# A change to a kernel

A Trainium2 kernel in Tile. Each change is traced through the code before it is run; then its result is given, and at the end why.

## The inputs

From the reference program:

~~~python
D_MODEL = 2048
BATCH = 1
SEQ = 256
DEPTH = 2
N_A_LAYERS = DEPTH // 2
N_B_LAYERS = DEPTH - N_A_LAYERS
EPS = 1e-6
GLA_HEADS = 4
GLA_KEY_DIM = D_MODEL // 2
GLA_VAL_DIM = D_MODEL
GLA_HEAD_K = GLA_KEY_DIM // GLA_HEADS
GLA_HEAD_V = GLA_VAL_DIM // GLA_HEADS
GLA_GATE_RANK = 16
GLA_GATE_NORMALIZER = 16.0
GLA_CHUNK = 64
MOBA_HEADS = 16
MOBA_HEAD_DIM = D_MODEL // MOBA_HEADS
MOBA_BLOCK = 256
MOBA_TOPK = 3
MOBA_Q_CHUNK = 32
REL_BUCKETS = 32
REL_MAX_DISTANCE = 128
FFN_HIDDEN = ((8 * D_MODEL // 3 + 255) // 256) * 256
CONV_WIDTH = 3
kernel_name = "yoco_gla_moba_convffn_t5bias"
_drawn_inputs = setup_inputs
def setup_inputs(seed: int = 0) -> dict:
    key = jax.random.key(seed)
    ks = jax.random.split(key, 21)
    f32 = jnp.float32
    def nrm(k, shape, scale):
        return jax.random.normal(k, shape, f32) * scale
    def gain(k, shape):
        return 1.0 + 0.02 * jax.random.normal(k, shape, f32)
    D, KD, VD, R = D_MODEL, GLA_KEY_DIM, GLA_VAL_DIM, GLA_GATE_RANK
    HD = MOBA_HEADS * MOBA_HEAD_DIM
    F = FFN_HIDDEN
    return {
        "x": nrm(ks[0], (BATCH, SEQ, D), 1.0),
        "gla_norm": gain(ks[1], (N_A_LAYERS, D)),
        "gla_w_in": nrm(ks[2], (N_A_LAYERS, D, 2 * KD + 2 * VD), D ** -0.5),
        "gla_gk_w1": nrm(ks[3], (N_A_LAYERS, D, R), D ** -0.5),
        "gla_gk_w2": nrm(ks[4], (N_A_LAYERS, R, KD), R ** -0.5),
        "gla_gk_b": nrm(ks[5], (N_A_LAYERS, KD), 0.1),
        "gla_o_norm": gain(ks[6], (N_A_LAYERS, GLA_HEAD_V)),
        "gla_w_out": nrm(ks[7], (N_A_LAYERS, VD, D), VD ** -0.5),
        "kv_norm": gain(ks[8], (D,)),
        "kv_w": nrm(ks[9], (D, 2 * HD), D ** -0.5),
        "k_norm_w": gain(ks[10], (MOBA_HEAD_DIM,)),
        "moba_norm": gain(ks[11], (N_B_LAYERS, D)),
        "moba_w_q": nrm(ks[12], (N_B_LAYERS, D, HD), D ** -0.5),
        "moba_q_norm": gain(ks[13], (N_B_LAYERS, MOBA_HEAD_DIM)),
        "moba_w_out": nrm(ks[14], (N_B_LAYERS, HD, D), HD ** -0.5),
        "rel_bias": nrm(ks[15], (REL_BUCKETS, MOBA_HEADS), 0.2),
        "ffn_norm": gain(ks[16], (DEPTH, D)),
        "ffn_w_up": nrm(ks[17], (DEPTH, D, 2 * F), D ** -0.5),
        "ffn_conv_w": nrm(ks[18], (DEPTH, CONV_WIDTH, 2 * F), CONV_WIDTH ** -0.5),
        "ffn_conv_b": nrm(ks[19], (DEPTH, 2 * F), 0.02),
        "ffn_w_down": nrm(ks[20], (DEPTH, F, D), F ** -0.5),
    }
def setup_inputs(seed=0):
    import zlib
    import numpy as np
    out = dict(_drawn_inputs(seed))
    spreads = {}
    factors = {'gla_o_norm': 4.389,
     'kv_norm': 8.0,
     'k_norm_w': 8.0,
     'moba_norm': 8.0,
     'moba_q_norm': 8.0,
     'ffn_norm': 3.051,
     'ffn_conv_b': 3.02,
     'rel_bias': 3.101}
    for name, (base, spread) in spreads.items():
        noise = np.random.default_rng([zlib.crc32(name.encode()), seed]).standard_normal(out[name].shape)
        drawn = base * np.exp(spread * noise) if base else spread * noise
        out[name] = __import__('jax').numpy.asarray(drawn.astype(out[name].dtype))
    for name, factor in factors.items():
        out[name] = (out[name] * factor).astype(out[name].dtype)
    return out
~~~

## The kernel

This version passes the check below. Parts that the changes do not touch are left out, as marked.

~~~python
import math
from contextlib import ExitStack
import concourse.bass as bass
import concourse.tile as tile
from concourse import mybir
from concourse._compat import with_exitstack
F32 = mybir.dt.float32
F32R = mybir.dt.float32r
I32 = mybir.dt.int32
AF = mybir.ActivationFunctionType
OP = mybir.AluOpType
AX = mybir.AxisListType
PSUM = bass.MemoryType.PSUM
DRAM = bass.MemoryType.DRAM
D = 2048
S = 256
KT = D // 128
NP = KT // 2
# ... lines 19 to 23 left out
F = 5632
FT = F // 128
EPS = 1e-6
NEG = -3.0e38
C_GN, C_KVN, C_MN, C_FN, C_ON, C_KN, C_QN, C_CW = 0, 16, 32, 48, 80, 84, 85, 86
C_CB = C_CW + 2 * 3 * 2 * FT
NC_COLS = C_CB + 2 * 2 * FT
# ... lines 31 to 40 stand in the diff
        self.nc, self.raw, self.parts = nc, raw, parts
        self.chunks, self.halves = [], []
        self.tiles, self.split = {}, {}
        self.n_dma = self.n_split = 0
        self.cuts, self.lead = {}, {}
        self.sums, self.slot = {}, None
    def add(self, w, g, cols):
        for c0 in range(0, cols, 2048):
            n = min(2048, cols - c0)
            for o in range(0, n, 1024):
                self.halves.append((len(self.chunks), o, "plain"))
            self.chunks.append((w, g, c0, n))
    def add_quads(self, w, g, order):
        for i, (_, seven) in enumerate(order):
            c = len(self.chunks)
            self.halves += ([(c, 0, "b11"), (c, 1024, "wide"), (c, 0, "t13"), (c, 0, "t24")] if seven else
                            [(c, 0, "wide"), (c, 1024, "wide")])
            self.chunks.append((w, g, 2048 * i, 2048))
    def _dma(self, upto):
        while self.n_dma < min(upto, len(self.chunks)):
            w, g, c0, n = self.chunks[self.n_dma]
            t = self.raw.tile([128, 2048], F32, name="wraw")
            for a, b in self.cuts.get(self.n_dma, ((0, n),)):
                rows = w[g, 128 * c0:128 * (c0 + n)].rearrange("(p c) -> p c", p=128)
                self.nc.sync.dma_start(t[:, a:b], rows[:, a:b])
# ... lines 66 to 69 left out
    def _sums(self, c):
        V, src = self.nc.vector, self.tiles[c]
# ... lines 72 to 75 left out
        self.sums[c] = {"t13": t13, "t24": t24}
    def prefetch(self, i):
        nc = self.nc
        while self.n_split < len(self.halves):
# ... lines 80 to 84 left out
            for c_, _, kind_ in self.halves[n:n + 3]:
                if kind_ == "b11" and c_ not in self.sums:
                    self._dma(c_ + 1)
                    self._sums(c_)
            src = self.sums[c][kind] if kind in ("t13", "t24") else self.tiles[c][:, o:o + 1024]
            if kind == "b11":
                src = src[:, :512]
# ... lines 92 to 96 left out
            for a, b in ((0, 512), (512, 1024)) if n == 0 else ((0, src.shape[1]),):
                nc.scalar.copy(hi[:, a:b], src[:, a:b])
                nc.vector.tensor_sub(lo[:, a:b], src[:, a:b], hi[:, a:b].bitcast(F32))
            self.split[n] = (hi, lo)
            self.n_split += 1
            if kind == "t24":
                del self.sums[c]
            if kind == "wide" and o == 1024 or kind == "plain" and (
                    self.n_split == len(self.halves) or self.halves[self.n_split][0] != c):
                del self.tiles[c]
                self._dma(c + 4)
    def get(self, i):
# ... lines 109 to 115 stand in the diff
    keep = ctx.enter_context(tc.tile_pool(name="keep", bufs=1))
    big = ctx.enter_context(tc.tile_pool(name="big", bufs=34))
    raw = ctx.enter_context(tc.tile_pool(name="raw", bufs=3))
    parts = ctx.enter_context(tc.tile_pool(name="parts", bufs=3))
    tmp = ctx.enter_context(tc.tile_pool(name="tmp", bufs=6))
    small = ctx.enter_context(tc.tile_pool(name="small", bufs=2))
    acc_ps = ctx.enter_context(tc.tile_pool(name="acc_ps", bufs=3, space=PSUM))
    mis_ps = ctx.enter_context(tc.tile_pool(name="mis_ps", bufs=2, space=PSUM))
    dram = ctx.enter_context(tc.tile_pool(name="dram", bufs=1, space=DRAM))
    def slot(shape, dt, name):
        return big.tile(shape, dt, name=name, tag="slot")
    def temp(name, shape=(128, 2, S), dt=F32):
        return tmp.tile(list(shape), dt, name=name, tag="temp")
# ... lines 129 to 155 stand in the diff
    def load_x(p):
        for i in range(2) if p == 0 else (slice(0, 2),):
            nc.sync.dma_start(h[p][:, i], xT[p].rearrange("a (b c) -> a b c", b=2)[:, i])
    ws.cuts = {0: ((0, 512), (512, 1024), (1024, 1536), (1536, 2048)), 1: ((0, 1024), (1024, 2048))}
    for p, at in ((0, (0, 0)), (1, (0, 512)), (2, (0, 1024)), (3, (1, 0)), (4, (1, 1024)), (5, (2, 0)), (6, (2, 0)),
                  (7, (3, 0))):
        ws.lead.setdefault(at, []).append(lambda p=p: load_x(p))
    w1f = slot([128, KT, 16], F32, "w1f")
    w2s = slot([17, KD], F32, "w2s")
    def load_rest():
        nc.sync.dma_start(w1f.rearrange("a b c -> a (b c)"), w1p)
# ... lines 167 to 193 stand in the diff
        y = temp("rs_y", shape)
        A.activation(y, m, AF.Ln)
        A.activation(y, y, AF.Exp, scale=-0.5)
        u = temp("rs_u", shape)
        A.activation(u, y, AF.Square)
        V.tensor_mul(u, u, m)
        V.tensor_scalar(u, u, -0.5, 1.5, op0=OP.mult, op1=OP.add)
        V.tensor_mul(dst, y, u)
    def spread_sum(ps, sq):
        halves_ = temp("sum_parts", dt=F32R)
# ... lines 204 to 219 stand in the diff
        later.append((cur[0] + steps, job))
    def step():
        due = [job for at, job in later if at <= cur[0]]
        later[:] = [(at, job) for at, job in later if at > cur[0]]
        for job in due:
            job()
        halves_ = ws.get(cur[0])
        cur[0] += 1
        return halves_
    def gemm(xs, kts):
        ps = acc_ps.tile([128, 2, 512], F32, name="acc")
        for q0 in range(0, kts, 4):
            hi, lo = step()
            order = [(k, b) for k in range(4) for b in range(2)]
            for k, b in sorted(order, key=lambda kb: kb[1]) if q0 == kts - 4 else order:
                kt = q0 + k
                x = xs(kt)
                c = k * 256 + b * 128
                T.matmul(ps[:, b, :], hi[:, c:c + 128], x, start=kt == 0, stop=False)
                T.matmul(ps[:, b, :S], lo[:, c:c + 128], x[:, :S], start=False, stop=kt == kts - 1)
        ws.prefetch(cur[0])
        return ps
    def gemm_tok(xs):
        ps = acc_ps.tile([128, 2, 512], F32, name="acc")
        for q0 in range(0, KT, 2):
            hi, lo = step()
            for k in range(2):
                kt = q0 + k
                x = xs(kt)
                wh, wl = hi[:, k * 512:(k + 1) * 512], lo[:, k * 512:(k + 1) * 512]
                for t in range(2):
                    xh, xl = x[:, 128 * t:128 * t + 128], x[:, S + 128 * t:S + 128 * t + 128]
                    T.matmul(ps[:, t, :], xh, wh, start=kt == 0, stop=False)
                    T.matmul(ps[:, t, :], xh, wl, start=False, stop=False)
                    T.matmul(ps[:, t, :], xl, wh, start=False, stop=kt == KT - 1)
        ws.prefetch(cur[0])
        return ps
    def rows(xs):
        return lambda kt: xs[kt // 2][:, kt % 2, :]
    def both(ps, name):
        t = temp(name)
        A.copy(t, ps[:, :, S:])
        V.tensor_add(t, t, ps[:, :, :S])
# ... lines 263 to 299 stand in the diff
        A.activation(v[1], ps[:, 1, :], AF.Copy, scale=r1)
    def mix(out_, v, n, ph, pl, p1):
        vh, vl = v[0][:, 0, n:n + 128], v[0][:, 1, n:n + 128]
        T.matmul(out_, vh, ph, start=True, stop=False)
        T.matmul(out_, vh, pl, start=False, stop=False)
        T.matmul(out_, vl, ph, start=False, stop=False)
        T.matmul(out_[:, 128:], v[1][:, n:n + 128], p1, start=False, stop=True)
# ... lines 307 to 320 left out
    def gate_rank():
        zps = bank("z", (128, 512))
        for kt in range(KT):
            T.matmul(zps, w1s[kt // 8][:, kt % 8, :], xs(kt), start=kt == 0, stop=kt == KT - 1)
# ... lines 325 to 361 left out
        ps = gemm_tok(xs)
        after((10, 3, 0, 0)[hd], lambda hd=hd, ps=ps: v_out(vg[hd], ps, nrm))
# ... lines 364 to 368 left out
    for hd in range(GH):
        ps = gemm(xs, KT)
        rstd = nrm.rstd
# ... lines 372 to 380 left out
        A.activation(eb, b, AF.Exp, scale=-1.0)
# ... lines 382 to 397 left out
    def gla_scores(hd):
        ke, qk = kie[hd], qq[hd]
        sp = bank("sT", (128, 384))
        jobs = [(0, 64, lambda a: ke[:, a, 0, 0, :], 0), (64, 128, lambda a: ke[:, a, 0, 1, :], 64),
                (128, 256, lambda a: qk[:, a, 384:512], 256),
                (256, 320, lambda a: ke[:, a, 1, 0, :], 128), (320, 384, lambda a: ke[:, a, 1, 1, :], 192)]
        for c0, c1, lhs, q0 in jobs:
            for a in range(2):
                T.matmul(sp[:, c0:c1], lhs(a), qk[:, a, q0:q0 + c1 - c0], start=a == 0, stop=a == 1)
        at = att[:, hd % 2, :]
        for c0 in (0, 256):
# ... lines 409 to 411 left out
    def gla_values(hd):
        at, v = att[:, hd % 2, :], vg[hd]
        o = slot([128, 4, S], F32, "o")
        sq = slot([128, 4, S], F32, "osq")
        for c in range(2):
            op = bank("oT", (128, 2, S))
            for i in range(2):
                n = (2 * c + i) * 128
                mix(op[:, i, :], v, n, attr[:, hd % 2, 0], attr[:, hd % 2, 1], at[:, 256:384])
            A.copy(o[:, 2 * c:2 * c + 2, :], op)
            A.activation(sq[:, 2 * c:2 * c + 2, :], op, AF.Square)
        V.tensor_add(sq[:, 0:2, :], sq[:, 0:2, :], sq[:, 2:4, :])
        V.tensor_add(sq[:, 0, :], sq[:, 0, :], sq[:, 1, :])
        heads[hd]["o"], heads[hd]["sq"] = o, sq
    def gla_norm(hd):
        sq = heads[hd].pop("sq")
        rp = bank("sum_o", (128, S))
        spread_sum(rp, sq[:, 0, :])
        r = rstd_o[:, hd, :]
        rsqrt(r, rp, 1.0 / HV, (128, S))
        heads[hd]["r"] = r
    for hd in range(GH):
        ps = gemm(xs, KT)
        q = both(ps, "q")
        V.scalar_tensor_tensor(q, q, 1.0 / 16.0, bc(rstd), op0=OP.mult, op1=OP.mult)
        eb = temp("eb")
        A.activation(eb, bcum[hd], AF.Exp)
        qk = qq[hd]
        V.tensor_mul(qk[:, :, :S], q, eb)
        A.copy(qk[:, :, 256:320], qk[:, :, 128:192])
# ... lines 442 to 448 stand in the diff
            g = both(ps, "g")
            V.tensor_mul(g, g, bc(rstd))
            A.activation(g, g, AF.Silu)
            V.tensor_mul(g, g, bc(heads[hd]["r"]))
            for i in range(2):
                V.scalar_tensor_tensor(g[:, i, :], heads[hd]["o"][:, 2 * c + i, :], col(C_ON + 2 * c + i),
# ... lines 455 to 487 stand in the diff
        for j in range(FT):
            ps = gemm(xs, KT)
            t = both(ps, "up")
            V.tensor_mul(t, t, bc(nrm.rstd))
            au = temp("au")
            for i in range(2):
                n = i * FT + j
                A.activation(au[:, i, :], t[:, i, :], AF.Identity, bias=col(cb + n),
                             scale=col(cw + 2 * 2 * FT + n))
                V.scalar_tensor_tensor(au[:, i, 1:], t[:, i, :S - 1], col(cw + 2 * FT + n), au[:, i, 1:],
                                       op0=OP.mult, op1=OP.add)
                V.scalar_tensor_tensor(au[:, i, 2:], t[:, i, :S - 2], col(cw + n), au[:, i, 2:],
                                       op0=OP.mult, op1=OP.add)
            A.activation(au[:, 0, :], au[:, 0, :], AF.Silu)
            V.tensor_mul(au[:, 0, :], au[:, 0, :], au[:, 1, :])
            if j % 2 == 0:
                hid.append(slot([128, 2, 2 * S], F32R, "hid"))
# ... lines 505 to 522 stand in the diff
            for k, seven in order:
                for n in ((1, 5, 7, 6, 4, 3, 2) if seven else (2, 3, 4, 8, 2, 3, 4, 8)):
                    left[n] += 3
            begun = set()
            def prod(n, x, w, f):
                hi, lo = (t[:, 512 * f:512 * f + 512] for t in w)
                if n not in p:
                    two = acc_ps.tile([128, 2, 512], F32, name="acc")
                    p.update({n: two[:, 0], {1: 6, 5: 7}[n]: two[:, 1]})
                for xp, wp in ((x[0], hi), (x[0], lo), (x[1], hi)):
                    left[n] -= 1
# ... lines 534 to 540 stand in the diff
            last = max(i for i, (k, seven) in enumerate(order) if seven)
            for i, (k, seven) in enumerate(order):
                for job in todo.get(i, ()):
                    job()
                if seven:
                    prod(1, part(k, 0, 0), step(), 0)
                    w = step()
                    prod(3, comb(k, 3), w, 0)
                    prod(2, part(k, 1, 0), w, 1)
                    w = step()
                    prod(5, comb(k, 0), w, 0)
                    prod(7, comb(k, 2), w, 1)
                    w = step()
                    prod(6, comb(k, 1), w, 0)
                    prod(4, part(k, 1, 1), w, 1)
# ... lines 556 to 657 stand in the diff
        oh = slot([32, 384], F32, "oh")
        rl = small.tile([32, MH], F32, name="rl", bufs=1)
        nc.gpsimd.dma_start(oh, onehot)
        nc.gpsimd.dma_start(rl, rel)
        bp = bank("biasrow", (MH, 384))
        T.matmul(bp, rl, oh, start=True, stop=True)
        brow = temp("brow", (MH, 384))
        A.copy(brow, bp)
        V.memset(brow[:, 0:127], NEG)
        bscr = dram.tile([MH, 384], F32, name="bscr")
        nc.gpsimd.dma_start(bscr, brow)
        for g in range(4):
            t = slot([128, 4, S], F32, "bias")
            s = bscr[:]
            nc.gpsimd.dma_start(t, bass.AP(tensor=s.tensor, offset=s.offset + 4 * g * 384,
                                           ap=[[1, 128], [384, 4], [1, S]]))
            bias.append(t)
# ... lines 675 to 681 stand in the diff
        V.tensor_reduce(ss, sq.rearrange("p t (h d) -> p (t h) d", d=128), axis=AX.X, op=OP.add)
        V.tensor_scalar(ss, ss, 1.0 / 128, EPS, op0=OP.mult, op1=OP.add)
        rr = small.tile([128, 8], F32, name="rr")
        nc.gpsimd.tensor_tensor(rr, ss, mhalf, op=OP.pow)
# ... lines 686 to 688 left out
    def features(t_, c, f, scale, c0):
        tp = bank("tr", (128, 2, S))
        for i in range(2):
            for t in range(2):
                T.transpose(tp[:, i, 128 * t:128 * t + 128],
                            t_[:, t, (2 * c + i) * 128:(2 * c + i + 1) * 128], ident)
        whole, halves_ = f[0][:, 2 * c:2 * c + 2, :], f[1][c]
        A.activation(whole, tp[:, :, :128], AF.Copy, scale=scale)
        hi, lo = halves_[:, :, 0, :], halves_[:, :, 1, :]
        A.activation(hi, tp[:, :, c0:], AF.Copy, scale=scale)
        V.scalar_tensor_tensor(lo, tp[:, :, c0:], scale, hi.bitcast(F32), op0=OP.mult, op1=OP.subtract)
    qf, kf, ox = [], [], []
    pts = [None] * MH
    p0s, p1s = [], []
    def softmax(hd):
        (q0, q1), (k0, k1) = qf[hd // 4], kf[hd // 4]
        q1, k1 = q1[hd // 2 % 2][:, hd % 2], k1[hd // 2 % 2][:, hd % 2]
        sp = bank("s", (128, 384))
        T.matmul(sp[:, 0:128], q0[:, hd % 4, :], k0[:, hd % 4, :], start=True, stop=True)
        for i, (a, b) in enumerate(((0, 0), (0, 1), (1, 0))):
            T.matmul(sp[:, 128:384], q1[:, a, :], k1[:, b, :], start=i == 0, stop=i == 2)
        s = temp("s", (128, 384))
        st = small.tile([128, 4], F32, name="st")
        bt = bias[hd // 4][:, hd % 4, :]
        for t, (c0, c1) in enumerate(((0, 128), (128, 384))):
            n = c1 - c0
            rev = bass.AP(tensor=bt.tensor, offset=bt.offset + n - 1, ap=[bt.ap[0], [-1, n]])
            V.tensor_tensor_reduce(s[:, c0:c1], sp[:, c0:c1], rev, -1.0, 3.0e38, OP.add, OP.min,
                                   st[:, t:t + 1])
            A.activation(s[:, c0:c1], s[:, c0:c1], AF.Exp, bias=st[:, t:t + 1], scale=-1.0,
                         accum_out=st[:, 2 + t:3 + t])
        V.reciprocal(st[:, 2:4], st[:, 2:4])
        for t, (c0, c1) in enumerate(((0, 128), (128, 384))):
            V.tensor_scalar(s[:, c0:c1], s[:, c0:c1], st[:, 2 + t:3 + t], None, op0=OP.mult)
        pts[hd] = s
    def turn(hd):
        s = pts[hd]
        tp = bank("pT", (128, 384))
        for c in range(3):
            T.transpose(tp[:, 128 * c:128 * c + 128], s[:, 128 * c:128 * c + 128], ident)
        if hd % 8 == 0:
            p1s.append(slot([128, 8, 128], F32, "p1"))
        if hd % 2 == 0:
            p0s.append(slot([128, 2, 2, S], F32R, "p0"))
        split(p0s[-1][:, hd % 2, 0], p0s[-1][:, hd % 2, 1], tp[:, :256])
        A.copy(p1s[-1][:, hd % 8], tp[:, 256:])
    def values(v, p):
        op = bank("o", (128, 2, S))
        for i in range(2):
            hd = 2 * p + i
            p0 = p0s[p][:, i]
            mix(op[:, i, :], v, (hd % 4) * 128, p0[:, 0], p0[:, 1], p1s[hd // 8][:, hd % 8])
        o = slot([128, 2, 2 * S], F32R, "ox")
        split(o[:, :, :S], o[:, :, S:], op)
# ... lines 743 to 750 stand in the diff
        t_ = head_norm(ps, "q")
        if g % 2 == 0:
            q8 = slot([128, 8, 128], F32, "q0")
        q1 = slot([128, 4, 2, 128], F32R, "q1")
        f = (q8[:, g % 2 * 4:g % 2 * 4 + 4], (q1[:, 0:2], q1[:, 2:4]))
        qf.append(f)
        for c in range(2):
            after(3 + c, lambda t_=t_, c=c, f=f: features(t_, c, f, 1.0, 128))
    xs = rows(xkv)
    for g in range(4):
        ps = gemm_tok(xs)
# ... lines 762 to 765 left out
        kf.append(f)
        for c in range(2):
            after(3 + c, lambda t_=t_, c=c, f=f: features(t_, c, f, kqw, 0))
        for i in range(4):
            after(5 + i, lambda i=i, g=g: softmax(4 * g + i))
            after(7 + i, lambda i=i, g=g: turn(4 * g + i))
    for g in range(4):
        ps = gemm_tok(xs)
        if g % 2 == 0:
            vm1 = slot([128, 2, 512], F32, "vm1")
        v = (slot([128, 2, 512], F32R, "vm0"), vm1[:, g % 2, :])
        v_out(v, ps, n_q)
# ... lines 778 to 787 stand in the diff
    g, _, n = w.shape
    full = n // 2048 * 2048
    body = w[:, :, :full].reshape(g, 128, full // 2048, 2048).transpose(0, 2, 1, 3).reshape(g, -1)
    return np.ascontiguousarray(np.concatenate([body, w[:, :, full:].reshape(g, -1)], axis=1))
def _groups(w, width):
    k, n = w.shape
    return _chunks(w.reshape(k // 128, 128, n // width, width).transpose(2, 1, 0, 3)
                   .reshape(n // width, 128, -1))
def _quads(w, orders):
    import numpy as np
    k, n = w.shape
    q = w.reshape(k // 256, 2, 128, n // 1024, 2, 512).transpose(3, 2, 0, 1, 4, 5)
    q = np.stack([q[..., 0, 0, :], q[..., 0, 1, :], q[..., 1, 1, :], q[..., 1, 0, :]], axis=3)
    q = np.stack([q[g][:, [k for k, _ in order]] for g, order in enumerate(orders)])
    return _chunks(q.reshape(n // 1024, 128, -1))
def _pairs(w):
    k, n = w.shape
    j = n // 256
    return _chunks(w.reshape(k // 128, 128, 2, j, 128).transpose(3, 1, 0, 2, 4).reshape(j, 128, -1))
def _buckets():
    import numpy as np
    d = np.arange(256)
    big = 16 + (np.log(np.maximum(d, 1).astype(np.float32) / np.float32(16))
                / np.float32(math.log(8.0)) * np.float32(16)).astype(np.int32)
    b = np.where(d < 16, d, np.minimum(big, 31))
    oh = np.zeros((32, 384), np.float32)
    oh[b, 127 + d] = 1.0
    return oh
def kernel(**inputs):
    import numpy as np
    import concourse.bacc as bacc
    from concourse.bass_utils import run_bass_kernel_spmd
    a = {k: np.asarray(v) for k, v in inputs.items()}
    def cols(v):
        return np.ascontiguousarray(v.reshape(-1, 128).T)
    def slab(t):
        return np.ascontiguousarray(t.reshape(NP, 2, 128, S).transpose(0, 2, 1, 3)).reshape(NP, 128, 2 * S)
    cst = np.concatenate(
        [cols(a["gla_norm"][0]), cols(a["kv_norm"]), cols(a["moba_norm"][0]), cols(a["ffn_norm"][0]),
         cols(a["ffn_norm"][1]), cols(a["gla_o_norm"][0]), cols(a["k_norm_w"]), cols(a["moba_q_norm"][0])]
        + [cols(a["ffn_conv_w"][l]) for l in range(2)] + [cols(a["ffn_conv_b"][l]) for l in range(2)], axis=1)
    win = a["gla_w_in"][0]
    i = np.arange(128)
    msk = np.concatenate([np.eye(128, dtype=np.float32),
# ... lines 832 to 837 stand in the diff
        "w2a": np.ascontiguousarray(np.concatenate([a["gla_gk_w2"][0], a["gla_gk_b"]], axis=0)),
        "w_k": _groups(win[:, KD:2 * KD], 256),
# ... lines 840 to 854 stand in the diff
    nc = bacc.Bacc("TRN2", target_bir_lowering=False, num_devices=1)
    args = [nc.dram_tensor(n, v.shape, mybir.dt.from_np(v.dtype), kind="ExternalInput").ap()
            for n, v in arrays.items()]
    args.append(nc.dram_tensor("out_0_dram", (2, 128, D), F32, kind="ExternalOutput").ap())
    with tile.TileContext(nc, schedule_with_timeline_sim=True) as tc:
        trunk(tc, *args)
    r = run_bass_kernel_spmd(nc, [arrays], core_ids=[0])
    y = np.asarray(r.results[0]["out_0_dram"])
    return np.ascontiguousarray(y.reshape(1, S, D))
~~~

## The check

Each version is built for the chip and then run in the instruction-level simulator with its race detector on. The run must end, and the outputs must be finite and agree with the reference within bounds. A version can fail by a data race, a semaphore race, a deadlock, NaN or inf, wrong values, a read of memory that it has not written, or a refusal by the build. The simulator fills memory that was never written with NaN and refuses most reads of bytes that still belong to an earlier tile. Tile gives a tile its slot at its first write; tiles of one tag take their slots in the order in which the code first writes them, while other ready work may be reordered; a deadlock over slots is found when the kernel is built. The race detector takes semaphore waits and drains, with what follows from them, as order. Queue order serves between TensorE's matmuls and transposes, except in the row-tile case below; on another engine it does not order a compute instruction's write after an earlier compute instruction's read, whatever the distance. It also counts as data races, when nothing orders them, two engines on one PSUM bank and 32-partition quadrant, reads included; two matmuls from different row tiles of one tiling mode into one bank and quadrant; and two Pool instructions in which different Q7 cores both read or both write the same 16 partitions, the cores being counted from each operand's start partition. A wait on an engine's compute instruction covers its earlier compute instructions. Most reads of SBUF or PSUM bytes last written under another tensor's name are refused, padding included.

## Change 1, to the kernel above

~~~diff
--- before.py
+++ after.py
@@ -31,10 +31,14 @@
 def _order(text):
     return [(int(k.rstrip("+")), k.endswith("+")) for k in text.split()]
 EARLY = (1, 3, 5, 7)
-ORDERS = [[_order("0 2 4 1+ 6 3+ 8 5+ 10 7+ 12 16 9+ 14 11+ 17 13+ 18 15+ 19 20 21"),
-           _order("0 2 4 6 8 10 1+ 12 3+ 14 5+ 16 7+ 17 9+ 18 11+ 19 13+ 20 15+ 21")],
-          [_order("0 2 4 1+ 6 3+ 8 5+ 10 7+ 12 16 9+ 14 11+ 17 13+ 18 15+ 19 20 21"),
-           _order("0 1+ 2 3+ 4 5+ 6 7+ 8 16 9+ 10 11+ 12 17 13+ 14 15+ 18 19 20 21")]]
+ORDERS = {
+    "go": [_order("0 1+ 2 3+ 4 5+ 6 7"), _order("0 2 4 1+ 6 3+ 5 7")],
+    "dn0": [_order("0 2 4 1+ 6 3+ 8 5+ 10 7+ 12 16 9+ 14 11+ 17 13+ 18 15+ 19 20 21"),
+            _order("0 2 4 6 8 1+ 10 3+ 12 5+ 14 7+ 16 9+ 17 11+ 18 13+ 19 15+ 20 21")],
+    "mo": [_order("0 2 4 1+ 5 3+ 6 7"), _order("0 2 4 1+ 6 3+ 5 7")],
+    "dn1": [_order("0 2 4 1+ 6 3+ 8 5+ 10 7+ 12 16 9+ 14 11+ 17 13+ 18 15+ 19 20 21"),
+            _order("0 1+ 2 3+ 4 5+ 6 7+ 8 16 9+ 10 11+ 12 17 13+ 14 15+ 18 19 20 21")],
+}
 class WeightStream:
     AHEAD = 2
     def __init__(self, nc, raw, parts):
@@ -109,7 +113,7 @@
         self.prefetch(i)
         return self.split.pop(i)
 @with_exitstack
-def trunk(ctx: ExitStack, tc: tile.TileContext, xT, cst, msk, w1p, w2a, w_k, w_qa, w_v, w_g, w_go,
+def trunk(ctx: ExitStack, tc: tile.TileContext, xT, x_tok, cst, msk, w1p, w2a, w_k, w_qa, w_v, w_g, w_go,
           w_up0, w_dn0, w_kk, w_kv, w_mq, w_mo, w_up1, w_dn1, rel, onehot, out):
     nc = tc.nc
     V, A, T = nc.vector, nc.scalar, nc.tensor
@@ -129,27 +133,26 @@
     def bank(name, shape):
         return mis_ps.tile(list(shape), F32, name=name, tag="bank")
     ws = WeightStream(nc, raw, parts)
-    plan = [(w_v, 4, 8192), (w_k, 4, 4096), (w_qa, 4, 4096), (w_g, 8, 4096), (w_go, 8, 4096),
-            (w_up0, FT, 4096), (w_dn0, 2, None),
-            (w_mq, 4, 8192), (w_kk, 4, 8192), (w_kv, 4, 8192), (w_mo, 8, 4096),
-            (w_up1, FT, 4096), (w_dn1, 2, None)]
+    plan = [(w_v, 4, 8192), (w_k, 4, 4096), (w_qa, 4, 4096), (w_g, 8, 4096), (w_go, "go", None),
+            (w_up0, FT, 4096), (w_dn0, "dn0", None),
+            (w_mq, 4, 8192), (w_kk, 4, 8192), (w_kv, 4, 8192), (w_mo, "mo", None),
+            (w_up1, FT, 4096), (w_dn1, "dn1", None)]
     for w, groups, cols in plan:
+        if cols is None:
+            for g, order in enumerate(ORDERS[groups]):
+                ws.add_quads(w, g, order)
+            continue
         for g in range(groups):
-            if cols:
-                ws.add(w, g, cols)
-            else:
-                ws.add_quads(w, g, ORDERS[int(w is w_dn1)][g])
+            ws.add(w, g, cols)
     ws.slot = slot
     hs = [slot([128, 2, 2, S], F32, f"h{p}") for p in range(NP // 2)]
     h = [hs[p // 2][:, p % 2] for p in range(NP)]
     cs = keep.tile([128, NC_COLS], F32, name="cs")
     mk = keep.tile([128, 256], F32, name="mk")
     ones = keep.tile([128, 128], F32R, name="ones")
-    one = keep.tile([128, 1], F32, name="one")
     kqw = keep.tile([128, 1], F32, name="kqw")
     mhalf = keep.tile([128, 8], F32, name="mhalf")
     V.memset(ones.bitcast(F32), 1.0)
-    V.memset(one, 1.0)
     A.preload_act_table_set("natural_log_exp_and_others")
     V.memset(mhalf, -0.5)
     A.dma_start(cs[:, :C_CW], cst[:, :C_CW])
@@ -167,27 +170,24 @@
         nc.sync.dma_start(w2s, w2a)
         nc.sync.dma_start(cs[:, C_CW:], cst[:, C_CW:])
         nc.sync.dma_start(mk, msk)
+        for c in range(4):
+            xt.append(slot([128, 2, 512], F32, "xt"))
+            nc.sync.dma_start(xt[c], x_tok[:, :, 512 * c:512 * c + 512].rearrange("t p f -> p t f"))
+    xt = []
     ws.lead[5, 0] = [load_rest]
     ws._dma(3)
     ident = mk[:, 0:128]
     tri = mk[:, 128:256].bitcast(I32)
     def col(c):
         return cs[:, c:c + 1]
-    def make_xw(p, c, name):
+    def make_xw(p, c, name, src):
         x = slot([128, 2, 2 * S], F32R, name)
         for i in range(2):
             n = col(c + 2 * p + i)
-            A.activation(x[:, i, :S], h[p][:, i, :], AF.Copy, scale=n)
-            V.scalar_tensor_tensor(x[:, i, S:], h[p][:, i, :], n, x[:, i, :S].bitcast(F32),
+            A.activation(x[:, i, :S], src[:, i, :], AF.Copy, scale=n)
+            V.scalar_tensor_tensor(x[:, i, S:], src[:, i, :], n, x[:, i, :S].bitcast(F32),
                                    op0=OP.mult, op1=OP.subtract)
         return x
-    def add_squares(p, acc):
-        if p == 0:
-            A.activation(acc, h[p], AF.Square)
-        else:
-            sq = temp("hsq")
-            A.activation(sq, h[p], AF.Square)
-            V.tensor_add(acc, acc, sq)
     def rsqrt(dst, src, scale, shape):
         m = temp("rs_m", shape)
         V.tensor_scalar(m, src, scale, EPS, op0=OP.mult, op1=OP.add)
@@ -204,16 +204,6 @@
         split(halves_[:, 0], halves_[:, 1], sq)
         for i in range(2):
             T.matmul(ps, ones, halves_[:, i], start=i == 0, stop=i == 1)
-    def token_rstd(acc, columns):
-        ps = bank("sum_h", (128, S + 2))
-        V.tensor_add(acc[:, 0], acc[:, 0], acc[:, 1])
-        spread_sum(ps[:, :S], acc[:, 0])
-        for t in range(2 if columns else 0):
-            T.matmul(ps[:, S + t:S + t + 1], acc[:, 0, 128 * t:128 * t + 128], one, start=True, stop=True)
-        n = S + 2 if columns else S
-        r = small.tile([128, S + 2], F32, name="rstd_h")
-        rsqrt(r[:, :n], ps[:, :n], 1.0 / D, (128, n))
-        return r
     cur = [0]
     later = []
     def after(steps, job):
@@ -263,37 +253,47 @@
         return t
     def bc(r):
         return r[:, None, :S].to_broadcast([128, 2, S])
-    def residual(ps, p):
-        V.tensor_add(h[p], h[p], ps[:, :, S:])
-        V.tensor_add(h[p], h[p], ps[:, :, :S])
     def split(dst_hi, dst_lo, src):
         A.copy(dst_hi, src)
         V.tensor_sub(dst_lo, src, dst_hi.bitcast(F32))
     class Norm:
-        def __init__(self, c, name, columns=False):
-            self.c, self.name, self.columns, self.xs = c, name, columns, []
-            self.acc = keep.tile([128, 2, S], F32, name="acc_sq", tag="acc_sq")
-        def operand(self, p):
-            self.xs.append(make_xw(p, self.c, self.name))
-        def feed(self, p):
-            self.operand(p)
-            add_squares(p, self.acc)
+        def __init__(self, c, name, along=False):
+            self.c, self.name, self.along, self.xs = c, name, along, []
+            self.ss = small.tile([128, 2, 4], F32, name="ss_n")
+        def operand(self, p, src):
+            self.xs.append(make_xw(p, self.c, self.name, src))
+        def square(self, t, c, src):
+            A.activation(temp("junk", (128, 512)), src, AF.Square, accum_out=self.ss[:, t, c:c + 1])
         def close(self):
-            self.rstd = token_rstd(self.acc, self.columns)
-    nrm = Norm(C_GN, "xw", True)
+            m = small.tile([128, 2], F32, name="m_n")
+            self.col = small.tile([128, 2], F32, name="col_n")
+            V.tensor_reduce(m, self.ss, axis=AX.X, op=OP.add)
+            V.tensor_scalar(m, m, 1.0 / D, EPS, op0=OP.mult, op1=OP.add)
+            nc.gpsimd.tensor_tensor(self.col, m, mhalf[:, :2], op=OP.pow)
+        def spread(self):
+            d = temp("diag", (128, 2, 128))
+            for t in range(2):
+                V.tensor_scalar(d[:, t], ident, self.col[:, t:t + 1], None, op0=OP.mult)
+            ps = bank("row", (128, S))
+            spread_sum(ps, d.rearrange("p a b -> p (a b)"))
+            self.rstd = small.tile([128, S], F32, name="rstd_h")
+            A.copy(self.rstd, ps)
+    nrm = Norm(C_GN, "xw")
     for p in range(2):
-        nrm.operand(p)
+        nrm.operand(p, h[p])
     for p in range(2, NP):
-        after(p - 1, lambda p=p: nrm.operand(p))
-    for p in range(NP):
-        after(8 + p, lambda p=p: add_squares(p, nrm.acc))
-    after(17, nrm.close)
+        after(p - 1, lambda p=p: nrm.operand(p, h[p]))
+    for c in range(4):
+        for t in range(2):
+            after(8 + 2 * c + t, lambda c=c, t=t: nrm.square(t, c, xt[c][:, t]))
+    after(16, nrm.close)
+    after(17, nrm.spread)
     xs = rows(nrm.xs)
     vg0 = [slot([128, 2, 512], F32R, f"vg0{hd}") for hd in range(GH)]
     vg1 = [slot([128, 2, 512], F32, f"vg1{i}") for i in range(2)]
     vg = [(vg0[hd], vg1[hd // 2][:, hd % 2, :]) for hd in range(GH)]
     def v_out(v, ps, n):
-        r0, r1 = (n.rstd[:, S + t:S + t + 1] for t in range(2))
+        r0, r1 = (n.col[:, t:t + 1] for t in range(2))
         A.activation(v[0][:, 0, :], ps[:, 0, :], AF.Copy, scale=r0)
         V.scalar_tensor_tensor(v[0][:, 1, :], ps[:, 0, :], r0, v[0][:, 0, :].bitcast(F32),
                                op0=OP.mult, op1=OP.subtract)
@@ -442,7 +442,23 @@
         V.tensor_mul(qk[:, :, 320:384], qk[:, :, 192:256], dec[hd][:, :, 2:3].to_broadcast([128, 2, 64]))
         for lag, job in ((2, gla_scores), (4, gla_values), (6, gla_norm)):
             after(lag, lambda job=job, hd=hd: job(hd))
-    go = []
+    def combine(k, halves_, into):
+        (a0, a1), (b0, b1) = halves_
+        t = temp("comb", (128, 4, 128))
+        V.tensor_add(t[:, 0], a1, b1)
+        V.tensor_sub(t[:, 1], t[:, 0], a0)
+        V.tensor_sub(t[:, 2], a0, a1)
+        V.tensor_sub(t[:, 3], b0, t[:, 1])
+        c = slot([128, 4, 2, 128], F32R, "comb")
+        split(c[:, :, 0], c[:, :, 1], t)
+        into[k] = c
+    def combine_parts(k, xs, into):
+        t = temp("whole")
+        V.tensor_add(t, xs[k][:, :, :S], xs[k][:, :, S:])
+        combine(k, [(t[:, i, :128], t[:, i, 128:]) for i in range(2)], into)
+    def sevens(name):
+        return {k for order in ORDERS[name] for k, seven in order if seven}
+    go, go_sums = [], {}
     for hd in range(GH):
         for c in range(2):
             ps = gemm(xs, KT)
@@ -455,33 +471,12 @@
                                        g[:, i, :], op0=OP.mult, op1=OP.mult)
             gx = slot([128, 2, 2 * S], F32R, "go")
             split(gx[:, :, :S], gx[:, :, S:], g)
+            if len(go) in sevens("go"):
+                combine(len(go), [(g[:, i, :128], g[:, i, 128:]) for i in range(2)], go_sums)
             go.append(gx)
-    def project(xs, kts, norms):
-        for p in range(NP):
-            ps = gemm(xs, kts)
-            residual(ps, p)
-            for n in norms:
-                n.feed(p)
-        for n in norms:
-            after(2, n.close)
-    def combine(k, halves_):
-        (a0, a1), (b0, b1) = halves_
-        t = temp("comb", (128, 4, 128))
-        V.tensor_add(t[:, 0], a1, b1)
-        V.tensor_sub(t[:, 1], t[:, 0], a0)
-        V.tensor_sub(t[:, 2], a0, a1)
-        V.tensor_sub(t[:, 3], b0, t[:, 1])
-        c = slot([128, 4, 2, 128], F32R, "comb")
-        split(c[:, :, 0], c[:, :, 1], t)
-        combos[k] = c
-    combos = {}
-    def combine_parts(k, hid):
-        t = temp("whole")
-        V.tensor_add(t, hid[k][:, :, :S], hid[k][:, :, S:])
-        combine(k, [(t[:, i, :128], t[:, i, 128:]) for i in range(2)])
     def ffn(layer, nrm, then):
         xs = rows(nrm.xs)
-        hid = []
+        hid, sums = [], {}
         whole = [None, None]
         cw = C_CW + layer * 3 * 2 * FT
         cb = C_CB + layer * 2 * FT
@@ -505,18 +500,15 @@
             split(hid[-1][:, j % 2, :S], hid[-1][:, j % 2, S:], au[:, 0, :])
             whole[j % 2] = (au[:, 0, :128], au[:, 0, 128:])
             if j % 2 and j // 2 in EARLY:
-                combine(j // 2, whole)
-        then(hid)
-    def down(layer, hid, ready, jobs):
-        def late(k):
-            return lambda: combine_parts(k, hid)
-        done = set(EARLY)
-        for b, order in enumerate(ORDERS[layer]):
-            new = [k for k, seven in order if seven and k not in done]
-            done |= set(new)
-            todo = dict(jobs.get(b, {}))
+                combine(j // 2, whole, sums)
+        then(hid, sums)
+    def down(name, xs, combos, res, done, jobs):
+        for b, order in enumerate(ORDERS[name]):
+            new = [k for k, seven in order if seven and k not in combos]
+            todo = dict(jobs if b else {})
             for i, k in enumerate(new):
-                todo.setdefault(2 + 2 * i, []).append(late(k))
+                todo.setdefault(2 * i if name == "mo" else 2 + 2 * i, []).append(
+                    lambda k=k: combine_parts(k, xs, combos))
             low = acc_ps.tile([128, 2, 512], F32, name="acc")
             p = {2: low[:, 0], 3: low[:, 1], 4: bank("p4", (128, 512)), 8: bank("p8", (128, 512))}
             left = dict.fromkeys(range(1, 9), 0)
@@ -534,7 +526,7 @@
                     T.matmul(p[n], xp, wp, start=n not in begun, stop=left[n] == 0)
                     begun.add(n)
             def part(k, i, t):
-                x = hid[k][:, i, 128 * t:]
+                x = xs[k][:, i, 128 * t:]
                 return x[:, :128], x[:, S:S + 128]
             def comb(k, f):
                 return combos[k][:, f, 0], combos[k][:, f, 1]
@@ -556,102 +548,74 @@
                 else:
                     for a in range(2):
                         w = step()
-                        for n, t, f in ((2, 0, a), (3, 0, 1 - a), (4, 1, a), (8, 1, 1 - a)):
+                        for n, t, f in ((2, 0, a), (4, 1, a), (3, 0, 1 - a), (8, 1, 1 - a)):
                             prod(n, part(k, a, t), w, f)
                 if i == last:
-                    sums = ready(b, p)
+                    r = [temp(f"c{n}", (128, 512)) for n in range(4)]
+                    A.copy(r[0], p[1])
+                    V.tensor_add(r[1], r[0], p[6])
+                    V.tensor_add(r[2], r[1], p[7])
+                    V.tensor_add(r[1], r[1], p[5])
+                    V.tensor_add(r[3], r[2], p[5])
+                    for n in range(4):
+                        nc.gpsimd.dma_start(r[n], res(n // 2, 2 * b + n % 2), accum_op=OP.add)
             ws.prefetch(cur[0])
-            sums(b, p)
-    def u_sums(p, r):
-        u3 = temp("u3", (128, 512))
-        if r is None:
-            r = [temp(f"c{i}", (128, 512)) for i in (0, 1)] + [u3, temp("c3", (128, 512))]
-            A.copy(r[0], p[1])
-            V.tensor_add(r[1], r[0], p[6])
-            V.tensor_add(u3, r[1], p[7])
-            V.tensor_add(r[1], r[1], p[5])
-            V.tensor_add(r[3], u3, p[5])
-            return r
-        u2 = temp("u2", (128, 512))
-        A.copy(u2, p[1])
-        V.tensor_add(r[0], r[0], p[1])
-        V.tensor_add(u2, u2, p[6])
-        V.tensor_add(u3, u2, p[7])
-        V.tensor_add(u2, u2, p[5])
-        V.tensor_add(r[1], r[1], u2)
-        V.tensor_add(r[2], r[2], u3)
-        V.tensor_add(r[3], r[3], u3)
-        V.tensor_add(r[3], r[3], p[5])
-        return r
-    hscr = dram.tile([2, 128, D], F32, name="hscr")
-    def turn_h(c, t):
-        tp = bank("hT", (128, 512))
-        for i in range(4):
-            T.transpose(tp[:, 128 * i:128 * i + 128], h[2 * c + i // 2][:, i % 2, 128 * t:128 * t + 128], ident)
-        x = temp("hT", (128, 512))
-        A.copy(x, tp)
-        nc.gpsimd.dma_start(hscr[t, :, 512 * c:512 * c + 512], x)
-    def last_down(hid):
-        def ready(b, p):
-            r = []
-            for t in range(2):
-                for c in range(2):
-                    x = temp("res", (128, 512))
-                    nc.gpsimd.dma_start(x, hscr[t, :, 1024 * b + 512 * c:1024 * b + 512 * c + 512])
-                    r.append(x)
-            u_sums(p, r)
-            def end(b, p):
-                for x, n, t, c in zip(r, (2, 3, 4, 8), (0, 0, 1, 1), (0, 1, 0, 1)):
-                    V.tensor_add(x, x, p[n])
-                    c0 = 1024 * b + 512 * c
-                    (A if n == 8 else nc.sync).dma_start(out[t, :, c0:c0 + 512], x)
-            return end
-        down(1, hid, ready, {})
-    hspill = dram.tile([NP, 128, 2 * S], F32, name="hspill")
-    def park(p):
-        nc.gpsimd.dma_start(hspill[p], h[p].rearrange("a b c -> a (b c)"))
-    def first_down(hid, nrm):
-        blocks = {}
-        def ready(b, p):
-            blocks[b] = r = u_sums(p, None)
-            def end(b, p):
-                for x, n in zip(r, (2, 3, 4, 8)):
-                    V.tensor_add(x, x, p[n])
-            return end
+            for n, i in ((0, 2), (2, 4), (1, 3), (3, 8)):
+                V.tensor_add(r[n], r[n], p[i])
+                done(n // 2, 2 * b + n % 2, r[n])
+    def scratch(name):
+        t = dram.tile([2, 128, D], F32, name=name)
+        return lambda a, c: t[a, :, 512 * c:512 * c + 512]
+    def onward(nrm, keep_row, parked=None):
+        sums = {}
+        def done(t, c, x):
+            sums[t, c] = x
+            nc.gpsimd.dma_start(keep_row(t, c), x)
+            nrm.square(t, c, x)
         def back(q, where):
-            r = blocks[q // 4]
             tp = where()
-            c, i0 = q % 4 // 2, q % 2 * 2
             for i in range(2):
                 for t in range(2):
-                    T.transpose(tp[:, i, 128 * t:128 * t + 128],
-                                r[2 * t + c][:, 128 * (i0 + i):128 * (i0 + i) + 128], ident)
-            V.tensor_add(h[q], h[q], tp)
-            nrm.feed(q)
-        def load_back(m):
-            hs[m] = slot([128, 2, 2, S], F32, "h")
-            for q in (2 * m, 2 * m + 1):
-                h[q] = hs[m][:, q % 2]
-                nc.gpsimd.dma_start(h[q], hspill[q].rearrange("a (b c) -> a b c", b=2))
+                    f = 128 * (q % 2 * 2 + i)
+                    T.transpose(tp[:, i, 128 * t:128 * t + 128], sums[t, q // 2][:, f:f + 128], ident)
+            nrm.operand(q, tp)
+            if parked is not None:
+                x = temp("hf")
+                A.copy(x, tp)
+                nc.gpsimd.dma_start(parked[q], x.rearrange("a b c -> a (b c)"))
         pair = []
         def in_acc():
             if not pair:
                 two = acc_ps.tile([128, 2, 512], F32, name="acc")
                 pair.extend(two[:, i].rearrange("p (a b) -> p a b", a=2) for i in range(2))
             return pair.pop(0)
-        jobs = {3 + q: [lambda q=q: back(q, in_acc)] for q in range(4)}
-        for m, i in enumerate((1, 2, 15, 16)):
-            jobs.setdefault(i, []).append(lambda m=m: load_back(m))
-        down(0, hid, ready, {1: jobs})
+        def in_bank():
+            return bank("hf", (128, 2, S))
+        return done, back, in_acc, in_bank
+    def middle(name, xs, combos, res, nrm, keep_row, at, feature_major, parked=None):
+        done, back, in_acc, in_bank = onward(nrm, keep_row, parked)
+        jobs = {}
+        for q, i in enumerate(at):
+            jobs.setdefault(i, []).append(lambda q=q: back(q, in_acc))
+        down(name, xs, combos, res, done, jobs)
         for q in range(4, NP):
-            after(1 + (q - 4) // 2, lambda q=q: back(q, lambda: bank("hf", (128, 2, S))))
-        after(5, nrm.close)
+            after(1 if feature_major else 1 + (q - 4) // 2,
+                  lambda q=q: back(q, in_acc if feature_major and q < 6 else in_bank))
+        after(2, nrm.close)
+        if feature_major:
+            after(3, nrm.spread)
+    rows1, rows2, rows3 = scratch("rows1"), scratch("rows2"), scratch("rows3")
+    hspill = dram.tile([NP, 128, 2 * S], F32, name="hspill")
+    def from_input(t, c):
+        return x_tok[t, :, 512 * c:512 * c + 512]
+    def last_down(hid, sums):
+        def done(t, c, x):
+            (A if t and c % 2 else nc.sync).dma_start(out[t, :, 512 * c:512 * c + 512], x)
+        down("dn1", hid, sums, rows3, done, {})
     n_ffn = Norm(C_FN, "xw")
-    project(rows(go), KT, [n_ffn])
-    for p in range(NP):
-        after(6 + 2 * p, lambda p=p: park(p))
-    n_q = Norm(C_MN, "xw", True)
-    ffn(0, n_ffn, lambda hid: first_down(hid, n_q))
+    middle("go", go, go_sums, from_input, n_ffn, rows1, (1, 1, 2, 2), True)
+    n_q = Norm(C_MN, "xw")
+    ffn(0, n_ffn, lambda hid, sums: middle("dn0", hid, sums, rows1, n_q, rows2, (2, 2, 3, 4), False, hspill))
     V.scalar_tensor_tensor(kqw, col(C_KN), 128.0 ** -0.5, col(C_QN), op0=OP.mult, op1=OP.mult)
     bias = []
     def bias_rows():
@@ -675,7 +639,7 @@
     def head_norm(ps, name):
         t_, sq = slot([128, 2, 512], F32, name), slot([128, 2, 512], F32, "hsq")
         for t in range(2):
-            r = n_q.rstd[:, S + t:S + t + 1]
+            r = n_q.col[:, t:t + 1]
             A.activation(sq[:, t, :], ps[:, t, :], AF.Square, scale=r)
             A.activation(t_[:, t, :], ps[:, t, :], AF.Copy, scale=r)
         ss = small.tile([128, 8], F32, name="ss")
@@ -743,8 +707,15 @@
         ox.append(o)
     xkv = []
     after(1, bias_rows)
+    hf = []
+    def fetch(m):
+        hf.append(slot([128, 2, 2, S], F32, "hf"))
+        for q in (0, 1):
+            nc.gpsimd.dma_start(hf[m][:, q], hspill[2 * m + q].rearrange("a (b c) -> a b c", b=2))
+    for m in range(NP // 2):
+        after(18 + m, lambda m=m: fetch(m))
     for p in range(NP):
-        after(26 + p, lambda p=p: xkv.append(make_xw(p, C_KVN, "xkv")))
+        after(26 + p, lambda p=p: xkv.append(make_xw(p, C_KVN, "xkv", hf[p // 2][:, p % 2])))
     xs = rows(n_q.xs)
     for g in range(4):
         ps = gemm_tok(xs)
@@ -778,10 +749,7 @@
         for c in range(2):
             after(1 + c, lambda v=v, p=2 * g + c: values(v, p))
     n_ffn = Norm(C_FN + KT, "xw")
-    project(rows(ox), KT, [n_ffn])
-    for c in range(4):
-        for t in range(2):
-            after(6 + 2 * (2 * c + t), lambda c=c, t=t: turn_h(c, t))
+    middle("mo", ox, {}, rows2, n_ffn, rows3, (1, 1, 2, 2), True)
     ffn(1, n_ffn, last_down)
 def _chunks(w):
     import numpy as np
@@ -832,6 +800,7 @@
                           (i[None, :] >= i[:, None]).astype(np.float32)], axis=1)
     arrays = {
         "xT": slab(np.ascontiguousarray(a["x"][0].T)),
+        "x_tok": np.ascontiguousarray(a["x"][0].reshape(2, 128, D)),
         "cst": np.ascontiguousarray(cst),
         "msk": np.ascontiguousarray(msk),
         "w1p": np.ascontiguousarray(a["gla_gk_w1"][0].reshape(KT, 128, 16).transpose(1, 0, 2)).reshape(128, -1),
@@ -840,15 +809,15 @@
         "w_qa": _groups(win[:, :KD], 256),
         "w_v": _groups(win[:, 2 * KD:2 * KD + VD], 512),
         "w_g": _groups(win[:, 2 * KD + VD:], 256),
-        "w_go": _groups(a["gla_w_out"][0], 256),
+        "w_go": _quads(a["gla_w_out"][0], ORDERS["go"]),
         "w_up0": _pairs(a["ffn_w_up"][0]),
-        "w_dn0": _quads(a["ffn_w_down"][0], ORDERS[0]),
+        "w_dn0": _quads(a["ffn_w_down"][0], ORDERS["dn0"]),
         "w_kk": _groups(a["kv_w"][:, :D], 512),
         "w_kv": _groups(a["kv_w"][:, D:], 512),
         "w_mq": _groups(a["moba_w_q"][0], 512),
-        "w_mo": _groups(a["moba_w_out"][0], 256),
+        "w_mo": _quads(a["moba_w_out"][0], ORDERS["mo"]),
         "w_up1": _pairs(a["ffn_w_up"][1]),
-        "w_dn1": _quads(a["ffn_w_down"][1], ORDERS[1]),
+        "w_dn1": _quads(a["ffn_w_down"][1], ORDERS["dn1"]),
         "rel": np.ascontiguousarray(a["rel_bias"]),
         "onehot": _buckets(),
     }
~~~

### Trace

1. Hunks in order.
 - `ORDERS` becomes a dict with "go", "dn0", "mo", "dn1". `trunk` gains `x_tok`. `plan` sends `w_go` and `w_mo` through `add_quads`.
 - `one` goes. `load_rest` adds four `xt` slots. `make_xw` takes `src`. `add_squares`, `token_rstd` and `residual` go.
 - `Norm` now squares token-major rows into `ss_n`, with `close` (Pool pow) and `spread` (diagonal, tag "bank").
 - `v_out` and `head_norm` read `n.col`. `combine` takes `into`. `go_sums` adds three slots.
 - `project` goes; `down` takes `name, xs, combos, res, done, jobs`. The residual arrives by an accumulating Pool DMA.
 - `middle` and `onward` handle transposes back. `hspill` is re-read by `fetch`. Host arrays follow.

2. Orders and weights. "go" gives 0,1,2,3,4,5,6,7 and 0,2,4,1,6,3,5,7; "mo" gives 0,2,4,1,5,3,6,7 and 0,2,4,1,6,3,5,7: each names 0..7 once. The new second row of "dn0" names 0..21 once. `_quads` with k=2048 gives 8 blocks of 2048 columns per group, matching `c0 = 2048*i`. In the plain branch, a=1 with f=1 picks the last 512 columns, `q[..., 1, 0, :]`, for n=2: correct, since n=2 is features 0..511. The reordered tuple (2, 4, 3, 8) keeps each (n, t, f) triple.

3. Is `xt` filled before its reader? `lead[5, 0]` belongs to chunk 5, requested by `_dma(c + 4)` when chunk 1 is retired, about step 3; `square` first runs at step 8. `xt = []` is executed before `ws._dma(3)`, which requests chunks 0..2 only. The lines that fire `lead` are left out, but `load_rest` served the same key before. The order holds.

4. Norm arithmetic. Eight `accum_out` writes fill `ss[:, t, c]`, t=0..1, c=0..3, before `close` at step 16 (last square at 8+6+1=15). The reduce gives [128,2]; the Pool `pow` reads SBUF only. `spread` builds ident times col, and ones-matmul column sums give col[n] on every partition. `v_out` for hd=0 runs at 8+10=18, after close. `rstd` has width S, and `bc` takes `:S`.

5. Combination of r. Old: r1=p1+p6, u3=r1+p7, r1+=p5, r3=u3+p5. New: the same with r2 as u3. r3 reads r2 before the accumulating DMA touches r2, and Tile tracks that reuse. Accumulation during DMA is SWDGE only according to the Trainium skill's DMA page, and `nc.gpsimd` issues it. End pairs (0,2), (2,4), (1,3), (3,8) match t=n//2, c=n%2.

6. Operands of `back`. The transposes write PSUM from SBUF. `make_xw` then reads one PSUM input plus an SBUF `x` and scalar `n`, within VectorE's limit of one PSUM tensor input.

7. Temporaries: 6 slots. Block 0 holds 4 in `sums`; `junk`, `whole`, `comb` and `hf` go through the other two, needing at most two at once. The `back` calls (at most index 4) precede block 1's r. No cycle in this tag.

8. Acc tiles: 3 slots of two banks each. In "go" block 1: `low` at i=0, pair for q0/q1 at i=1, pair for q2/q3 at i=2, then {1,6} at i=3 reuses the first pair, whose readers depend only on block 0's sums. In "dn0" the jobs at 2,2,3,4 precede 1+ at index 5. After the down pass, q4 and q5 take one pair beside the first up-gemm's tile. It closes.

9. Bank tag: `mis_ps` has bufs=2. `down` takes `bank("p4")` and `bank("p8")`, both written from the first plain k to the end of the block. So does any other "bank" tile get written inside a block? In "dn0" and "dn1" nothing pending uses one; in "go" the q-phase lags (at most 6) expired during the 32 g-phase steps. Block 1 jobs use `in_acc`. "mo" remains.

10. "mo", block 0. The last V group, g=3, leaves `cur` at N. Then `for c in range(2): after(1 + c, lambda v=v, p=2 * g + c: values(v, p))` queues `values(v, 6)` at N+1 and `values(v, 7)` at N+2. Next comes `middle("mo", ox, {}, rows2, ...)`, whose `down` starts immediately.
 - i=0, k=0, plain. a=0: `step()` at cur=N; neither job is due. `prod` writes p[2], p[4], p[3], p[8]: both bank slots are now taken, by p4 and p8.
 - a=1: `step()` at cur=N+1 runs `values(v, 6)`, which does `op = bank("o", (128, 2, S))` and writes it with `mix`. This is a third live tile in a tag of two.
 - i=1, a=0: `step()` at N+2 runs `values(v, 7)`, a fourth.

11. Can p4 or p8 be released first? left[4] and left[8] reach 0 only at the last plain k. The order is "0 2 4 1+ 5 3+ 6 7", so p8 is still written at k=6 and k=7, and its reader is `V.tensor_add(r[n], r[n], p[i])` at the end of block 0. Those matmuls read `part(6, ...)` and `part(7, ...)`, that is ox[6] and ox[7], which come from `split(o[:, :, :S], o[:, :, S:], op)` in `values(v, 6)` and `values(v, 7)`. The cycle: op waits for a slot of p4 or p8; p4 and p8 wait for their k=6 matmuls; these wait for ox[6]; ox[6] waits for op.

12. Could scheduling avoid it? Tiles of one tag are first written in code order, and p4 and p8 are written a step before "o", so op cannot overtake them. Previously `project` used `gemm`, which held only an acc tile, leaving both banks to the late `values`; the removed block took that freedom with it.

13. Remaining places. `combine_parts(1)` and (3) at i=0 and i=2 read ox[1] and ox[3], long since made. Slots in ffn: 8 xw + 22 hid + 4 early combos = 34, as before. `fetch` at 18..21 precedes `make_xw` at 26..33, and `hspill` is written by step 3. `n_ffn.spread`, three steps after `down` has ended, precedes the first `bc(nrm.rstd)`.

14. Weighing. One fault found: the two PSUM bank slots are held by p4 and p8 of the "mo" projection while the last two `values` jobs, which feed that projection, still need one. It depends on no timing and arises on every schedule. The forecast is a slot deadlock found while the kernel is built. The main residual doubt is a builder refusal of the accumulating DMA met earlier, on which the Trainium skill shows no prohibition.

Verdict before the run: it deadlocks (chance of passing: 4 in 100).

### Result

The version deadlocked.

~~~text
DeadlockException: Deadlock detected!
Tile o_12191 (needed by I-12192, InstMatmult from kernel.py::303) is waiting for a slot of tag 'bank' of pool 'mis_ps' (bufs=2); all of that tag's slots are held by p4_12167, p8_12168.
Tile wraw_12240 (needed by I-12241, InstDMACopy from kernel.py::69) is waiting for a slot of tag 'wraw' (without tag= or offset=, a tile's tag is its name) of pool 'raw' (bufs=3); all of that tag's slots are held by wraw_12103, wraw_12125, wraw_12159.
If the tiles on a line above must be live at the same time, raise bufs= for their tag or give some of them another tag.
  line 828, in kernel: with tile.TileContext(nc, schedule_with_timeline_sim=True) as tc:
~~~

## Trying a fix

Steps 10 and 11 found it: the waiting `o_12191` is the tile of `values(v, 6)`, queued by `after(1 + c, ...)`, while `p4_12167` and `p8_12168` hold both `bank` slots in block 0 of "mo". The second line, `wraw_12240`, is the weight stream stalled behind it.

~~~diff
--- before.py
+++ after.py
@@ -748,5 +748,5 @@
         v_out(v, ps, n_q)
         for c in range(2):
-            after(1 + c, lambda v=v, p=2 * g + c: values(v, p))
+            after(1 + c if g < 3 else 0, lambda v=v, p=2 * g + c: values(v, p))
     n_ffn = Norm(C_FN + KT, "xw")
     middle("mo", ox, {}, rows2, n_ffn, rows3, (1, 1, 2, 2), True)
~~~

Both last `values` jobs now run in the first `step()` of "mo", before any `prod`, so each `o` is written and copied out before p4 and p8 are first written. PSUM is full, 3 * 2 + 2 banks, so order is the only room. No tile is added; `ox`, two `comb` and the remaining slots stay far below 34. Block 1 of "mo" repeats the order of "go", which was scheduled. What remains is a fault or numerical error further on. Chance of passing: 87 in 100.

The patched version passed the check.

The run confirms that the deadlock is gone; it was not run on a chip. The patch cures the fault and gives up the delay that let `values(v, 6)` and `values(v, 7)` follow the first steps of "mo". The forecast's "order is the only room" is false: `acc_ps` has three slots, `low` takes one, and {1, 6} first takes another at the fourth k, so an `o` written in the first steps could have had its tile there. No other printed place needs mending.

## Why change 1 failed

Tiles of one tag are first written in the order in which the code writes them, as the stated check says. A job that makes an operand of a block therefore cannot take a slot behind tiles with which that block holds every slot of the tag to its end. Before the change `project` ran `gemm`, which takes only an `acc` tile, so both "bank" slots stayed free for the late `values` jobs.

On a chip. The build stops while the instructions are being ordered, so no program exists and nothing reaches a chip.

The trace in hindsight. The forecast was right. Steps 10 and 11 decided it, and they hold.

Step 3 is false where it says chunk 5 is "requested by `_dma(c + 4)` when chunk 1 is retired". With c=1 the call is `_dma(5)`, and `while self.n_dma < min(upto, len(self.chunks))` stops after chunk 4. In the printed lines chunk 5 is first requested by `_dma(6)`, when chunk 2 is retired. That step also rested on left-out lines for firing `lead`.

The patched version still issues the accumulating DMA, which settles step 14's doubt about a refusal. It also keeps the `xt` loads, the diagonal spread and the temporaries of steps 3, 4 and 7.

To carry over. When a block holds every slot of a tag until its end, list the deferred jobs that fall due inside it. Check whether any needs that tag to produce an operand the block must consume before it releases the slots.
